# A change to a kernel

A Trainium2 kernel in Tile for eight cores. Each change is traced through the code before it is run; then its result is given, and at the end why.

## The inputs

From the reference program:

~~~python
D_MODEL = 1024
BATCH = 1
SEQ = 512
DEPTH = 1
MIX = D_MODEL // 2
GM_CHUNK = 128
GM_GROUPS = 4
GM_GW = MIX // GM_GROUPS
CONV_WIDTH = 4
LRU_BLOCKS = 8
LRU_BW = MIX // LRU_BLOCKS
LRU_C = 8.0
N_HEADS = 8
HEAD_DIM = MIX // N_HEADS
N_KV = 2
HPG = N_HEADS // N_KV
CMP_LEN = 32
CMP_STRIDE = 16
SLC_LEN = 64
SLC_TOPN = 8
WIN = 512
Q_BLOCK = 128
NSA_Q = N_HEADS * HEAD_DIM
NSA_KV = N_KV * HEAD_DIM
POOL_WINDOWS = (2, 4, 8, 16)
POOL_GROUPS = len(POOL_WINDOWS)
POOL_GW = MIX // POOL_GROUPS
N_BRANCH = 4
N_GROUPS = 4
EXPERTS_PER_GROUP = 4
N_EXPERTS = N_GROUPS * EXPERTS_PER_GROUP
EXPERT_TOPK = 2
D_EXPERT = D_MODEL // 2
EPS = 1e-6
NEG_INF = -1e30
FORCE_SCORE = 1e6
IN_SPLITS = (MIX, MIX, MIX, MIX, NSA_Q, 6 * NSA_KV, 3 * N_HEADS, MIX, N_BRANCH * D_MODEL)
N_IN = sum(IN_SPLITS)
kernel_name = 'hybrid_gated_mixers_hier_moe'
_gather_bg = jax.vmap(jax.vmap(_gather_blocks))
~~~

The reference program's inputs, by name, type and shape, before any split over the cores:

~~~text
x: bfloat16 [1, 512, 1024]
norm1_g: bfloat16 [1, 1024]
w_in: bfloat16 [1, 1024, 7960]
gm_norm_g: bfloat16 [1, 512]
gm_ws: bfloat16 [1, 4, 128, 128]
gm_b: bfloat16 [1, 4, 128]
conv_w: bfloat16 [1, 4, 512]
conv_b: bfloat16 [1, 512]
lru_wa: bfloat16 [1, 8, 64, 64]
lru_ba: bfloat16 [1, 512]
lru_wx: bfloat16 [1, 8, 64, 64]
lru_bx: bfloat16 [1, 512]
lru_lambda: bfloat16 [1, 512]
cmp_pe: bfloat16 [1, 2, 32, 64]
cmp_w1: bfloat16 [1, 2, 2, 2048, 64]
cmp_w2: bfloat16 [1, 2, 2, 64, 64]
pool_w: bfloat16 [1, 4, 128, 128]
pool_scale: bfloat16 [1, 512]
w_branch: bfloat16 [1, 4, 512, 1024]
w_out: bfloat16 [1, 1024, 1024]
norm2_g: bfloat16 [1, 1024]
router_w_group: bfloat16 [1, 1024, 4]
router_b_group: bfloat16 [1, 4]
router_w_expert: bfloat16 [1, 1024, 16]
router_b_expert: bfloat16 [1, 16]
moe_w_gate: bfloat16 [1, 16, 1024, 512]
moe_w_up: bfloat16 [1, 16, 1024, 512]
moe_w_down: bfloat16 [1, 16, 512, 1024]
final_norm_g: bfloat16 [1024]
~~~

## The kernel

This version passes the check below. Parts that the changes do not touch are left out, as marked.

~~~python
import ml_dtypes
import numpy as np
import concourse.bass as bass
from concourse import mybir
BF = mybir.dt.bfloat16
F16 = mybir.dt.float16
F32 = mybir.dt.float32
ACT = mybir.ActivationFunctionType
ALU = mybir.AluOpType
X = mybir.AxisListType.X
ALL = ("core_a", "core_b", "hbm")
QUAD = ("core_a", "core_b")
GROUPS = [list(range(8))]
EPS = 1e-6
NEG = -1e30
OFF = 1000.0
def input_shard_spec():
    return {
        "x": (None, ALL, None),
        "gm_norm_g": (None, ALL),
        "gm_ws": (None, QUAD, None, None),
        "gm_b": (None, QUAD, None),
# ... lines 23 to 35 left out
def const_tables():
    i = np.arange(128)
    eye = (i[:, None] == i[None, :]).astype(np.float32)
    diag = np.where(i[None, :] <= i[:, None], 0.0, NEG)
    t = (np.arange(4)[None, :, None] * 128 + i[:, None, None])
    n = np.arange(32)[None, None, :]
    cmask = np.where((16 * n + 31 <= t) & (n < 31), 0.0, NEG).reshape(128, 128)
    before = (i[:, None] < i[None, :]).astype(np.float32)
    upto = (i[:, None] <= i[None, :]).astype(np.float32)
    cb = np.concatenate([eye, diag, cmask, before, np.ones((128, 128)), upto], 1)
    iota = np.broadcast_to(i[None, :] - OFF, (128, 128))
    ch = np.concatenate([eye, iota], 1)
    pair = (i[:, None] % 64 == i[None, :] % 64).astype(np.float32)
    valid = (t[:, :, 0] >= 31).astype(np.float32)
    cf = np.concatenate([pair, valid], 1)
    pools = []
    for w in (2, 4, 8, 16):
        s, tt = i[:, None], i[None, :]
        inside = (s <= tt) & (s > tt - w)
        first = inside / np.minimum(tt + 1, w) - eye
        later = inside / w - eye
        corner = (s - 128 > tt - w) / w
        pools.append(np.concatenate([first, later, corner], 1))
    return (
        cb.astype(ml_dtypes.bfloat16),
        ch.astype(np.float16),
        cf.astype(np.float32),
        np.stack(pools).astype(np.float16),
    )
def kernel(tc, ins, outs):
    nc = tc.nc
    V, A, P, G, S = nc.vector, nc.scalar, nc.tensor, nc.gpsimd, nc.sync
    ins = {k: v[:] for k, v in ins.items()}
# ... lines 69 to 74 left out
    ET = mybir.EngineType
    SYNC = mybir.DependencyInfo(mybir.DependencyClass.Sync, mybir.DependencyReason.DATA)
# ... lines 77 to 79 left out
    ):
        def st(name, shape, dt, tag=None):
            return sb.tile(shape, dt, name=name, tag=tag or name)
        pending, issued = [], []
        def queue(dst, src):
            pending.append((dst, src))
        def pump(n, after=None, depth=800):
            for _ in range(min(n, len(pending))):
                dst, src = pending.pop(0)
                size = 1
                for d in dst.shape:
                    size *= d
                d = S.dma_start(out=dst, in_=src)
                if after is not None:
                    tc.add_manual_dep(d.ins, after.ins.name, SYNC, reason="pace the weight loads")
                ahead = size / 512
                for kb, prev in reversed(issued):
                    ahead += kb
                    if ahead > depth:
                        tc.add_manual_dep(d.ins, prev.ins.name, SYNC, reason="pace the weight loads")
                        break
                issued.append((size / 512, d))
        psp = tc.psum_pool(name="ps", bufs=1)
        psp_pool = psp.__enter__()
        def pt_(tag, shape, dt=F32):
            return psp_pool.tile(shape, dt, name="ps" + tag, tag=tag, bufs={"s": 4, "t": 1, "o": 1, "b": 2}[tag])
        x_sb = st("x_sb", [128, 512], BF)
        for h in range(2):
            S.dma_start(out=x_sb[64 * h : 64 * h + 64], in_=ins["x"][0, :, 512 * h : 512 * h + 512])
        pid = S.partition_id()
        cb = st("cb", [128, 768], BF)
        ch = st("ch", [128, 256], F16)
        cf = st("cf", [128, 132], F32)
        idb, dmask, cmask = cb[:, 0:128], cb[:, 128:256], cb[:, 256:384]
        before, ones, upto = cb[:, 384:512], cb[:, 512:640], cb[:, 640:768]
        idh, iota = ch[:, 0:128], ch[:, 128:256]
        pair, valid = cf[:, 0:128], cf[:, 128:132]
        idf = st("idf", [128, 128], F32)
        hc = st("hc", [128, 5], F32)
        V.memset(hc[:, 0:1], -0.5)
        V.memset(hc[:, 1:2], EPS)
        V.memset(hc[:, 2:4], 1.0)
        V.memset(hc[:, 4:5], EPS / 256)
        nhalf, epsc, epsu = hc[:, 0:1], hc[:, 1:2], hc[:, 4:5]
        A.activation(out=hc[:, 3:4], in_=hc[:, 2:3], func=ACT.Sqrt)
        A.dma_start(out=cf[:], in_=t_cf[:, :])
        def gain(name, src, eng):
            g = st(name, [128, 512], BF)
            for h in range(2):
                eng.dma_start(
                    out=g[64 * h : 64 * h + 64], in_=src[:, 512 * h : 512 * h + 512].to_broadcast([64, 512])
                )
            return g
        g1 = gain("g1", ins["norm1_g"], A)
        A.dma_start(out=ch[:], in_=t_ch[:, :])
        hi = slice(64, 128)
        rec = st("rec", [128, 515], F16)
        hid = st("hid", [128, 32], F16)
        vcD = st("vcD", [128, 4, 64], F16)
        prm = st("prm", [10, 128], BF)
        G.memset(rec[hi, 0:3], 0.0)
        G.memset(hid[:, 31:32], 0.0)
        G.memset(prm[:], 0.0)
        G.memset(vcD[:], 0.0)
        w1 = st("w1", [128, 32, 128], BF)
        V.memset(w1[0:64, :, 64:128], 0.0)
        V.memset(w1[64:128, :, 0:64], 0.0)
        win = ins["w_in"][0].rearrange("(k p) n -> p k n", p=128)
        wT = st("wT", [128, 8, 4, 2, 64], BF)
        wM = st("wM", [128, 8, 324], BF)
        wmg = st("wmg", [128, 8, 4, 128], BF)
        kvg = S.snap((pid // 4) * 64)
        c64 = S.snap(pid * 64)
        c128 = S.snap(pid * 128)
        def wload(dst, base, var, n):
            queue(dst, win[:, :, bass.ds(var + base, n)])
        wload(wT[:, :, 1, 0], 2048, c64, 64)
        wload(wT[:, :, 1, 1], 1536, c64, 64)
        wload(wT[:, :, 2, 0], 2560 + 256, kvg, 64)
        wload(wT[:, :, 2, 1], 2560 + 512, kvg, 64)
        pump(4, depth=9999)
        queue(cb[:], t_cb[:, :])
# ... lines 162 to 184 left out
        pw = st("pw", [128, 64], BF)
        queue(pw[:], ins["pool_w"][0, 0])
        gb = st("gb", [64, 128], BF)
        queue(gb[:], ins["gm_b"][0].to_broadcast([64, 128]))
        for n in (3, 1, 0, 2):
            wload(wmg[:, :, n], 3864 + 1024 * n, c128, 128)
        wb = st("wb", [128, 4, 4, 128], BF)
        for n in (3, 1, 0, 2):
            queue(wb[:, n], ins["w_branch"][0, n].rearrange("(p q) d -> p q d", q=4))
        n_mix = len(pending)
        wo = st("wo", [128, 8, 1024], BF)
        wov = ins["w_out"][0].rearrange("(k p) d -> p k d", p=128)
        for k in range(8):
            queue(wo[:, k : k + 1], wov[:, k : k + 1])
        n_out = len(pending) - n_mix
        g2 = st("g2", [128, 512], BF)
        g3 = st("g3", [128, 512], BF)
        for g, src in ((g2, ins["norm2_g"]), (g3, ins["final_norm_g"].unsqueeze(0))):
            for h in range(2):
                queue(g[64 * h : 64 * h + 64], src[:, 512 * h : 512 * h + 512].to_broadcast([64, 512]))
        wr = st("wr", [128, 8, 20], BF)
        queue(wr[:, :, 0:4], ins["router_w_group"][0].rearrange("(k p) g -> p k g", p=128))
        queue(wr[:, :, 4:20], ins["router_w_expert"][0].rearrange("(k p) g -> p k g", p=128))
        br = st("br", [64, 20], BF)
        queue(br[:, 0:4], ins["router_b_group"].to_broadcast([64, 4]))
        queue(br[:, 4:20], ins["router_b_expert"].to_broadcast([64, 16]))
        n_small = len(pending) - n_mix - n_out
        wg = st("wg", [128, 2, 8, 512], BF)
        wu = st("wu", [128, 2, 8, 512], BF)
# ... lines 214 to 216 left out
        for e in range(2):
            for w, nm in ((wg, "moe_w_gate"), (wu, "moe_w_up")):
                v = ins[nm][0, ev[e]].rearrange("o (k p) f -> p (o k) f", p=128)
                for k in range(0, 8, 2):
                    queue(w[:, e, k : k + 2], v[:, k : k + 2])
        for e in range(2):
            v = ins["moe_w_down"][0, ev[e]].rearrange("o (k p) f -> p (o k) f", p=128)
            for k in range(4):
                queue(wd[:, e, k : k + 1], v[:, k : k + 1])
        def rms(srcs, tag, tot, scale=1.0, hidden=None, up=1.0):
            sq = st("sq" + tag, [128, 512], F32, "sq")
            ss = st("ss" + tag, [128, len(srcs)], F32)
            w = 512 // len(srcs)
            for j, src in enumerate(srcs):
                A.activation(
                    out=sq[:, w * j : w * j + w], in_=src, func=ACT.Square, scale=scale, accum_out=ss[:, j : j + 1]
                )
            for j in range(len(srcs)):
                P.matmul(tot[:], pair, ss[:, j : j + 1], start=j == 0, stop=j == len(srcs) - 1)
            if hidden:
                hidden()
            rs = st("rs" + tag, [128, 2], F32)
            A.activation(out=rs[:, 0:1], in_=tot[:], func=ACT.Sqrt, scale=1.0 / 1024 / up**2, bias=epsc if up == 1.0 else epsu)
            V.reciprocal(rs[:, 1:2], rs[:, 0:1])
            return rs[:, 1:2]
        hn = st("hn", [128, 512], F16)
        rs1 = rms([x_sb[:]], "1", pt_("s", [128, 1]))
        V.scalar_tensor_tensor(hn[:], x_sb[:], rs1, g1[:], ALU.mult, ALU.mult)
        hp = pt_("s", [128, 4, 128], F16)
        for k in range(4):
            P.transpose(hp[:, k], hn[:, 128 * k : 128 * k + 128], idh)
        hT = st("hT", [128, 8, 64], F16)
        for j, nm in enumerate(("conv_b", "lru_ba", "lru_bx", "lru_lambda")):
            A.dma_start(out=prm[4 + j : 5 + j, 64:128], in_=ins[nm])
        A.dma_start(out=prm[0:4, 64:128], in_=ins["conv_w"][0])
        A.dma_start(out=prm[8:9, 0:64], in_=ins["gm_norm_g"])
        A.dma_start(out=prm[9:10, 0:64], in_=ins["pool_scale"])
        A.activation(out=hc[:, 3:4], in_=hc[:, 2:3], func=ACT.Softplus)
# ... lines 255 to 257 left out
        H = st("H", [128, 8, 8, 64], F16)
        with tc.collective(replica_groups=GROUPS, shared_outs=[H[:]], sems=2) as cc:
# ... lines 260 to 266 left out
            for j in range(2):
                cc.wait_inc(cc.sems[j], incs[j], acquire=[H[:, 4 * j : 4 * j + 4]])
        Hk = [H[:, k].rearrange("p r t -> p (r t)") for k in range(8)]
        warm = pt_("t", [128, 256])
        for k in range(14):
            P.matmul(warm[:], idh, ch[:], start=True, stop=True)
        pump(n_mix, after=ready)
        def proj(j, p=None, ks=range(8)):
            p = p or pt_("b", [128, 512])
            for k in ks:
                P.matmul(p[:], wT[:, k, j].rearrange("p a b -> p (a b)"), Hk[k], start=k == 0, stop=k == 7)
            return p
# ... lines 279 to 283 left out
        V.tensor_copy(out=qT[64:128], in_=qT[0:64])
        A.copy(out=rec[hi, 3:515], in_=pB[hi])
# ... lines 286 to 288 left out
        V.tensor_copy(out=lf[:], in_=prp[:])
        lb = st("lb", [128, 5], F32)
        V.tensor_scalar(lb[hi, 0:2], lf[hi, 5:7], 0.5, None, ALU.mult)
        A.activation(out=lb[hi, 2:3], in_=lf[hi, 7:8], func=ACT.Softplus, scale=-1.0)
# ... lines 293 to 300 left out
        A.activation(out=hc[:, 3:4], in_=hc[:, 2:3], func=ACT.Exp)
        proj(2, pC, range(4, 8))
        kT = st("kT", [128, 512], F16)
        V.tensor_copy(out=kT[:], in_=pC[:])
# ... lines 305 to 309 left out
        M = st("M", [128, 4, 324], F16)
        sS, pr, pT = {}, {}, {}
        def scores(i):
            n = 128 * (i + 1)
            sS[i] = [pt_("s", [128, 512]) for a in range(2)]
            for a in range(2):
                lo = slice(64 * a, 64 * a + 64)
                P.matmul(
                    sS[i][a][:, 0:n], qT[lo, 128 * i : n], kT[lo, 0:n], start=True, stop=False, skip_group_check=True
                )
            for a in range(2):
                P.matmul(sS[i][a][:, n - 128 : n], idb, dmask, start=False, stop=True, skip_group_check=True)
            for a in range(2):
                V.tensor_reduce(nmx[:, i, a : a + 1], sS[i][a][:, 0:n], X, ALU.max, negate=True)
        def expo(i):
            n = 128 * (i + 1)
            pr[i] = [sb.tile([128, 512], F16, name="pr%d" % a, bufs=2) for a in range(2)]
            for a in range(2):
                A.activation(
                    out=pr[i][a][:, 0:n], in_=sS[i][a][:, 0:n], func=ACT.Exp, bias=nmx[:, i, a : a + 1],
                    accum_out=rsum[:, i, 1 + a : 2 + a],
                )
        def gates(i):
            A.activation(out=gt[:, i], in_=M[:, i, 320:323], func=ACT.Tanh, scale=0.5)
        def weigh(i):
            n = 128 * (i + 1)
            V.reciprocal(coef[:, i, 1:3], rsum[:, i, 1:3])
            V.scalar_tensor_tensor(coef[:, i, 1:3], gt[:, i, 1:3], 1.0, coef[:, i, 1:3], ALU.add, ALU.mult)
            for a in range(2):
                V.tensor_scalar(pr[i][a][:, 0:n], pr[i][a][:, 0:n], coef[:, i, 1 + a : 2 + a], None, ALU.mult)
        def flip(i, eng):
            tp = pt_("t", [128, 2, 4, 128], F16)
            for a in range(2):
                for j in range(i + 1):
                    P.transpose(tp[:, a, j], pr[i][a][:, 128 * j : 128 * j + 128], idh)
            pT[i] = sb.tile([128, 2, 4, 128], F16, name="pT", bufs=2)
            (A.copy if eng is A else V.tensor_copy)(out=pT[i][:, :, 0 : i + 1], in_=tp[:, :, 0 : i + 1])
        P.matmul(yT[:], vcD[:, 0], Hk[0], start=True, stop=False, skip_group_check=True)
        def pv(i):
            for a in range(2):
                for j in range(i + 1):
                    P.matmul(
                        yT[:, 128 * i : 128 * i + 128], M[:, j, 64 * a : 64 * a + 64], pT[i][:, a, j],
                        start=False, stop=False, skip_group_check=True,
                    )
        def tokens(i, eng):
            p = pt_("b", [128, 324])
            for k in range(8):
                P.matmul(p[:, 0:323], Hk[k][:, 128 * i : 128 * i + 128], wM[:, k, 0:323], start=k == 0, stop=k == 7)
            (A.copy if eng is A else V.tensor_copy)(out=M[:, i, 0:323], in_=p[:, 0:323])
        tg = [st("tg%d" % n, [128, 512], F16) for n in range(4)]
        gate_ps = {}
        def branch_gate(n, tag="b", act=True):
            p = pt_(tag, [128, 512])
            for k in range(8):
                P.matmul(p[:], wmg[:, k, n], Hk[k], start=k == 0, stop=k == 7)
            gate_ps[n] = p
            if act:
                gate_tanh(n)
        def gate_tanh(n):
            A.activation(out=tg[n][:], in_=gate_ps[n][:], func=ACT.Tanh, scale=0.5)
        xcp = pt_("b", [128, 512])
# ... lines 372 to 374 left out
        A.activation(out=xc[hi], in_=xcp[hi], func=ACT.Identity, bias=lf[hi, 4:5])
# ... lines 376 to 381 left out
        P.matmul(rp[hi], wax[hi, 0], xc[hi], start=True, stop=True)
        P.matmul(ip[hi], wax[hi, 1], xc[hi], start=True, stop=True)
        tr, ti = st("tr", [128, 512], F32), st("ti", [128, 512], F32)
        A.activation(out=tr[hi], in_=rp[hi], func=ACT.Tanh, bias=lb[hi, 0:1], scale=0.5)
        A.activation(out=ti[hi], in_=ip[hi], func=ACT.Tanh, bias=lb[hi, 1:2], scale=0.5)
# ... lines 387 to 395 left out
        A.activation(out=la[hi], in_=tr[hi], func=ACT.Exp, bias=lb[hi, 3:4], scale=lb[hi, 3:4])
        A.activation(out=lt[hi], in_=tr[hi], func=ACT.Tanh, bias=lb[hi, 4:5], scale=lb[hi, 4:5])
        a2 = st("a2", [128, 512], F32)
# ... lines 399 to 411 left out
        pDv = pD[:].rearrange("p (n l) -> p n l", l=16)
        A.copy(out=kc[:, 0, 0:31], in_=pDv[:, 0:31])
        V.tensor_copy(out=kc[:, 1, 0:31], in_=pDv[:, 1:32])
        pv(1)
        flip(2, V)
        wsp = pt_("s", [128, 128], BF)
        P.transpose(wsp[:], ws[:], idb)
        wsT = st("wsT", [128, 128], BF)
        pep = pt_("s", [128, 32], BF)
        P.transpose(pep[:], per[:].rearrange("l c d -> l (c d)"), idb[0:32, 0:32])
        V.tensor_copy(out=kc[:, :, 31], in_=pep[:].rearrange("p (j l) -> p j l", j=2))
        V.tensor_tensor(wsT[:], wsp[:], upto, ALU.mult)
        V.tensor_copy(out=idf[:], in_=idh)
        tokens(3, V)
        pv(2)
        A.activation(out=a2[hi], in_=a2[hi], func=ACT.Sqrt)
        hq = pt_("s", [128, 512])
        for l in range(32):
            P.matmul(hq[:, 0:32], w1[:, l], kc[:, l // 16, :, l % 16], start=l == 0, stop=l == 31)
        pA = proj(0)
        hb = st("hb", [128, 1], F32)
        V.tensor_copy(out=hb[:], in_=hq[:, 31:32])
        A.activation(out=hid[:, 0:31], in_=hq[:, 0:31], func=ACT.Gelu_apprx_tanh, bias=hb[:])
# ... lines 435 to 437 left out
        A.activation(out=vg[:], in_=M[:, :, 128:192], func=ACT.Gelu_apprx_tanh)
# ... lines 439 to 450 left out
        V.tensor_copy(out=hid4[64:128], in_=hid[64:128].unsqueeze(1).to_broadcast([64, 4, 32]))
        V.tensor_copy(out=kcT[:], in_=kcp[0:64, 0:32])
# ... lines 453 to 461 left out
        with tc.collective(replica_groups=GROUPS, shared_outs=[vsa[:]], sems=1) as cc:
            inc = cc.remote_dma_broadcast_einops(vsa[:], vss[:], remote_sem=cc.sems[0], repeat="R p f -> S p R f")
            cc.wait_inc(cc.sems[0], inc, acquire=[vsa[:]])
        V.scalar_tensor_tensor(ti[hi], a2[hi], 0.5, ti[hi], ALU.mult, ALU.mult)
        pd = st("pd", [128, 512], F16)
        V.tensor_copy(out=pd[:], in_=pdp[:])
        ug = st("ug", [128, 512], F16)
        A.activation(out=ug[:], in_=pA[:], func=ACT.Gelu_apprx_tanh)
# ... lines 470 to 484 left out
        A.activation(out=cpr[:], in_=csb[:], func=ACT.Exp)
# ... lines 486 to 508 left out
        V.tensor_copy(out=cpt[:], in_=cptp[:])
# ... lines 510 to 518 left out
        def branch(n, tag, first=False, final=False):
            p = pt_(tag, [128, 512])
            for q in range(4):
                P.matmul(p[:], wb[:, n, q], Y[n][:, q], start=q == 0, stop=q == 3)
            if first:
                V.scalar_tensor_tensor(acc[:], tg[n][:], 1.0, p[:], ALU.add, ALU.mult)
            else:
                prod = sb.tile([128, 512], F32, name="prod", bufs=2)
                V.scalar_tensor_tensor(prod[:], tg[n][:], 1.0, p[:], ALU.add, ALU.mult)
                dst = mrg[:].rearrange("p s t -> p (s t)") if final else acc[:]
                last.append(V.tensor_tensor(dst, acc[:], prod[:], ALU.add))
        pump(n_out + n_small)
        pump(3)
        Y = [st("Y%d" % n, [128, 4, 512], F16) for n in range(4)]
        with tc.collective(replica_groups=GROUPS, shared_outs=[y[:] for y in Y], sems=4) as cc:
            incs = {}
            def send_y(n, src):
                incs[n] = cc.remote_dma_broadcast_einops(
                    Y[n][:], src, remote_sem=cc.sems[n], repeat="R (p q) f -> S (R p) q f", sizes=dict(q=4)
                )
# ... lines 539 to 545 left out
            V.scalar_tensor_tensor(
                mx[:], mxp[:].rearrange("p (i t) -> p i t", i=4), gmn,
                gb[:].unsqueeze(1).to_broadcast([64, 4, 128]), ALU.mult, ALU.add,
            )
            mixed = V.tensor_tensor(yab[0:64], mx[:].rearrange("p i t -> p (i t)"), ug[0:64], ALU.mult)
            send_y(0, yab[0:64])
            for n in (3, 1, 2, 0):
                cc.wait_inc(cc.sems[n], incs[n], acquire=[Y[n][:]])
        pump(5, after=mixed)
        branch(3, "b", first=True)
        branch(1, "b")
        branch_gate(0, "s")
        branch(2, "s")
        branch(0, "b", final=True)
        A.activation(out=hc[:, 3:4], in_=hc[:, 2:3], func=ACT.Sqrt)
        psp.__exit__(None, None, None)
        psp = tc.psum_pool(name="ps2", bufs=8, reuse_waits="tile")
        psp_pool = psp.__enter__()
        def ps(shape, dt=F32):
            return psp_pool.tile(shape, dt, name="psb", tag="b")
        def keep_warm(n):
            w = ps([128, 256])
            for _ in range(n):
                P.matmul(w[:], idh, ch[:], start=True, stop=True)
        MT = st("MT", [128, 8, 64], F16)
        with tc.collective(replica_groups=GROUPS, shared_outs=[MT[:]], sems=1) as cc:
            inc = cc.remote_dma_broadcast_einops(MT[:], mrg[:], remote_sem=cc.sems[0], rearrange="R p S f -> S p R f")
            cc.wait_inc(cc.sems[0], inc, acquire=[MT[:]])
        keep_warm(14)
        po = ps([128, 512])
        for h in range(2):
            r = slice(64 * h, 64 * h + 64)
            for rep in range(2):
                P.matmul(po[r], idb[r, r], x_sb[r], start=rep == 0, stop=False, skip_group_check=True)
        for k in range(8):
            for h in range(2):
                P.matmul(
                    po[64 * h : 64 * h + 64], MT[:, k], wo[:, k, 512 * h : 512 * h + 512],
                    start=False, stop=k == 7, skip_group_check=True,
                )
        pump(4, after=last[-1])
        hg = st("hg", [128, 512], F16)
        rs2 = rms([po[:]], "2", ps([128, 1]), 0.5, hidden=lambda: V.scalar_tensor_tensor(hg[:], po[:], 0.5 / 16, g2[:], ALU.mult, ALU.mult), up=16.0)
        A.activation(out=hc[:, 3:4], in_=hc[:, 2:3], func=ACT.Exp)
        tn = st("tn", [128, 512], F16)
        V.tensor_scalar(tn[:], hg[:], rs2, None, ALU.mult)
        T = st("T", [128, 4, 2, 512], F16, "wmg")
        C = st("C", [128, 4, 2], F32)
        taken = st("taken", [128, 4, 16], BF)
        with tc.collective(replica_groups=GROUPS, shared_outs=[T[:], C[:], taken[:]], sems=3) as cc:
            inc = 0
            for h in range(2):
                inc += cc.remote_dma_broadcast_einops(
                    T[:, :, h], tn[64 * h : 64 * h + 64], remote_sem=cc.sems[0],
                    repeat="R (p q) f -> S (R p) q f", sizes=dict(q=4),
                )
            ttp = ps([128, 4, 128], F16)
            for k in range(4):
                P.transpose(ttp[:, k], hg[:, 128 * k : 128 * k + 128], idh)
            tt = st("tt", [128, 4, 2, 64], F16)
            V.tensor_copy(out=tt[:].rearrange("p k h t -> p (k h t)"), in_=ttp[:].rearrange("p k t -> p (k t)"))
# ... lines 607 to 628 left out
            V.tensor_scalar(r1[:, 5:6], r1[:, 4:5], 1.0, r1[:, 2:3], ALU.add, ALU.mult)
            V.tensor_scalar(cm2[:], em[:], top[:, 1:2], r1[:, 4:5], ALU.is_equal, ALU.mult)
            V.reciprocal(r1[:, 6:7], r1[:, 5:6])
            V.tensor_tensor(cmb[:], cmb[:], cm2[:], ALU.add)
            gone = V.tensor_scalar(cmb[:], cmb[:], r1[:, 6:7], None, ALU.mult)
            inc2 = cc.remote_dma_broadcast_einops(
                C[:], cmb[:], remote_sem=cc.sems[1], rearrange="R (p q) (S e) -> S (R p) q e", sizes=dict(q=4, e=2)
            )
            picks = st("picks", [64, 16], BF)
            V.tensor_scalar(picks[:], cmb[:], 0.0, None, ALU.is_gt)
            inc3 = cc.remote_dma_broadcast_einops(
                taken[:], picks[:], remote_sem=cc.sems[2], repeat="R (p q) e -> S (R p) q e", sizes=dict(q=4)
            )
            cc.wait_inc(cc.sems[0], inc, acquire=[T[:]])
            cc.wait_inc(cc.sems[1], inc2, acquire=[C[:]])
            cc.wait_inc(cc.sems[2], inc3, acquire=[taken[:]])
        h2 = st("h2", [128, 512], F32, "a2")
        V.tensor_scalar(h2[:], po[:], 0.5, None, ALU.mult)
        pump(99, after=gone)
        keep_warm(18)
        msk = st("msk", [128, 4, 2], BF)
        V.tensor_scalar(msk[:], C[:], 0.0, None, ALU.is_gt)
        cw16 = st("cw16", [128, 4, 2], F16)
        pos = ps([128, 4, 2])
        P.matmul(
            pos[:].rearrange("p q e -> p (q e)"), before, msk[:].rearrange("p q e -> p (q e)"),
            start=True, stop=False, skip_group_check=True,
        )
        for j in range(3):
            P.matmul(
                pos[:, j + 1 : 4], ones, msk[:, j : j + 1].to_broadcast([128, 3 - j, 2]),
                start=False, stop=j == 2, skip_group_check=True,
            )
        pm = st("pm", [128, 4, 2], F16)
        V.scalar_tensor_tensor(pm[:], msk[:], -OFF, pos[:], ALU.mult, ALU.add)
        sel = st("sel", [128, 4, 2, 128], F16, "la")
        V.tensor_tensor(
            sel[:].rearrange("p q e s -> p (q e) s"), iota.unsqueeze(1).to_broadcast([128, 8, 128]),
            pm[:].rearrange("p q e -> p (q e)").unsqueeze(2).to_broadcast([128, 8, 128]), ALU.is_equal,
        )
        V.tensor_copy(out=cw16[:], in_=C[:])
        XT = st("XT", [128, 8, 2, 128], F16, "Y0")
        for k2 in range(4):
            p = ps([128, 2, 256])
            for kk in range(2):
                k = 2 * k2 + kk
                for q in range(4):
                    P.matmul(
                        p[:, kk], T[:, q, k // 4, 128 * (k % 4) : 128 * (k % 4) + 128],
                        sel[:, q].rearrange("p e s -> p (e s)"), start=q == 0, stop=q == 3,
                    )
            (V.tensor_copy if k2 % 2 else A.copy)(
                out=XT[:, 2 * k2 : 2 * k2 + 2].rearrange("p k e s -> p k (e s)"), in_=p[:]
            )
        selT = st("selT", [128, 2, 4, 128], F16, "tr")
        wsl = st("wsl", [128, 2], F32)
        wsp2 = ps([128, 2])
        for e in range(2):
            p = ps([128, 4, 128], F16)
# ... lines 688 to 695 left out
        cnt = st("cnt", [1, 1], mybir.dt.int32)
# ... lines 697 to 699 left out
        for e in range(2):
            pg, pu = ps([128, 4, 128]), ps([128, 4, 128])
            for f in range(4):
                for k in range(8):
                    P.matmul(pg[:, f], wg[:, e, k, 128 * f : 128 * f + 128], XT[:, k, e], start=k == 0, stop=k == 7)
            for f in range(4):
                for k in range(8):
                    P.matmul(pu[:, f], wu[:, e, k, 128 * f : 128 * f + 128], XT[:, k, e], start=k == 0, stop=k == 7)
            sg = sb.tile([128, 4, 128], F32, name="sg", bufs=2)
            A.activation(out=sg[:], in_=pg[:], func=ACT.Tanh, scale=0.5)
            V.scalar_tensor_tensor(sg[:], sg[:], 1.0, pg[:], ALU.add, ALU.mult)
            V.tensor_tensor(hd[:, e], sg[:], pu[:], ALU.mult)
        for e in range(2):
            for h in range(2):
                p = ps([128, 512])
                for f in range(4):
                    P.matmul(p[:], hd[:, e, f], wd[:, e, f, 512 * h : 512 * h + 512], start=f == 0, stop=f == 3)
                if h:
                    V.tensor_scalar(o[:, e, h], p[:], wsl[:, e : e + 1], None, ALU.mult)
                else:
                    A.mul(o[:, e, h], p[:], wsl[:, e : e + 1])
        O = st("O", [128, 2, 8, 256], BF, "H")
        op = [st("op%d" % c, [128, 2, 4, 256], BF, "Y%d" % (2 + c)) for c in range(2)]
        def overflow():
            full = ps([128, 4, 16])
            P.matmul(
                full[:].rearrange("p q e -> p (q e)"), before, taken[:].rearrange("p q e -> p (q e)"),
                start=True, stop=False, skip_group_check=True,
            )
            for j in range(3):
                P.matmul(
                    full[:, j + 1 : 4], ones, taken[:, j : j + 1].to_broadcast([128, 3 - j, 16]),
                    start=False, stop=j == 2, skip_group_check=True,
                )
            late = st("late", [128, 4, 16], BF)
            V.tensor_scalar(late[:], full[:], 128.0, None, ALU.is_ge)
            S.dma_start(out=lated[:, :].rearrange("(p q) e -> p q e", q=4), in_=late[:])
            mine = st("mine", [64, 16], BF)
            S.dma_start(out=mine[:], in_=lated[bass.ds(S.snap(pid * 64), 64), :])
            V.scalar_tensor_tensor(cmb[:], cmb[:], 0.5, mine[:], ALU.mult, ALU.mult)
            tnp = ps([128, 4, 128], F16)
            for k in range(4):
                P.transpose(tnp[:, k], tn[:, 128 * k : 128 * k + 128], idh)
            V.tensor_copy(out=tt[:].rearrange("p k h t -> p k (h t)"), in_=tnp[:])
            with tc.For_i(0, 16, 1) as e:
                for w, nm in ((wg, "moe_w_gate"), (wu, "moe_w_up"), (wd, "moe_w_down")):
                    S.dma_start(out=w[:, 0], in_=ins[nm][0, bass.ds(e, 1)].rearrange("o (k p) f -> p (o k) f", p=128))
                pg, pu = ps([64, 512]), ps([64, 512])
                for p, w in ((pg, wg), (pu, wu)):
                    for k in range(8):
                        P.matmul(p[:], tt[:, k % 4, k // 4], w[:, 0, k], start=k == 0, stop=k == 7)
                sg = st("sgo", [64, 512], F32, "sq")
                A.activation(out=sg[:], in_=pg[:], func=ACT.Tanh, scale=0.5)
                V.scalar_tensor_tensor(sg[:], sg[:], 1.0, pg[:], ALU.add, ALU.mult)
                V.tensor_tensor(sg[:], sg[:], pu[:], ALU.mult)
                ho = st("ho", [64, 512], BF, "tg0")
                V.tensor_scalar(ho[:], sg[:], cmb[:, 0:1], None, ALU.mult)
                V.tensor_copy(out=cm2[:, 0:15], in_=cmb[:, 1:16])
                V.tensor_copy(out=cmb[:, 0:15], in_=cm2[:, 0:15])
                hop = ps([128, 4, 64], BF)
                for f in range(4):
                    P.transpose(hop[:, f], ho[:, 128 * f : 128 * f + 128], idb[0:64, 0:64])
                hoT = st("hoT", [128, 4, 64], BF, "tg1")
                V.tensor_copy(out=hoT[:], in_=hop[:])
                p = ps([128, 512])
                for h in range(2):
                    for f in range(4):
                        P.matmul(
                            p[64 * h : 64 * h + 64], hoT[:, f], wd[:, 0, f, 512 * h : 512 * h + 512],
                            start=f == 0, stop=f == 3, skip_group_check=True,
                        )
                V.tensor_tensor(h2[:], h2[:], p[:], ALU.add)
        lated = nc.dram_tensor("lated", [512, 16], BF)
        with tc.collective(replica_groups=GROUPS, shared_outs=[O[:]], sems=2) as cc:
            incs = []
            for c in range(2):
                for q in range(4):
                    p = ps([128, 2, 256])
                    for h in range(2):
                        for e in range(2):
                            P.matmul(
                                p[:, h], selT[:, e, q], o[:, e, h, 256 * c : 256 * c + 256], start=e == 0, stop=e == 1
                            )
                    (V.tensor_copy if q % 2 else A.copy)(out=op[c][:, :, q], in_=p[:])
                incs.append(
                    sum(
                        cc.remote_dma_broadcast_einops(
                            O[64 * h : 64 * h + 64, c], op[c][:, h], remote_sem=cc.sems[c],
                            rearrange="R (S p) q f -> S (p q) R f",
                        )
                        for h in range(2)
                    )
                )
            most = nc.values_load(cnt[0:1, 0:1], min_val=0, max_val=512)
            with tc.If(most > 128):
                overflow()
            A.activation(out=hc[:, 3:4], in_=hc[:, 2:3], func=ACT.Sqrt)
            sums = []
            for c in range(2):
                p = ps([128, 256])
                P.matmul(p[:], idf, h2[:, 256 * c : 256 * c + 256], start=True, stop=False, skip_group_check=True)
                sums.append(p)
            fg = st("fg", [128, 2, 256], BF)
            def gained(c):
                V.tensor_tensor(fg[:, c], sums[c][:], g3[:, 256 * c : 256 * c + 256], ALU.mult)
            for c in range(2):
                cc.wait_inc(cc.sems[c], incs[c], acquire=[O[:, c]])
                for r in range(8):
                    P.matmul(sums[c][:], idb, O[:, c, r], start=False, stop=r == 7, skip_group_check=True)
                if c == 0:
                    gained(0)
        rs3 = rms([p[:] for p in sums], "3", ps([128, 1]), hidden=lambda: gained(1))
        F = st("F", [128, 2, 4, 2, 256], BF, "wT")
        rsq = st("rsq", [128, 4, 1], F32)
        with tc.collective(replica_groups=GROUPS, shared_outs=[F[:], rsq[:]], sems=3) as cc:
            incs = [
                sum(
                    cc.remote_dma_broadcast_einops(
                        F[:, c, :, h], fg[64 * h : 64 * h + 64, c], remote_sem=cc.sems[c],
                        repeat="R (p q) f -> S (R p) q f", sizes=dict(q=4),
                    )
                    for h in range(2)
                )
                for c in range(2)
            ]
            inc = cc.remote_dma_broadcast_einops(
                rsq[:], rs3[0:64], remote_sem=cc.sems[2], repeat="R (p q) f -> S (R p) q f", sizes=dict(q=4)
            )
            for c in range(2):
                cc.wait_inc(cc.sems[c], incs[c], acquire=[F[:, c]])
            cc.wait_inc(cc.sems[2], inc, acquire=[rsq[:]])
        ov = out[0].rearrange("(p q) (h c d) -> p q h c d", q=4, h=2, c=2)
        for c in range(2):
            for q in range(4):
                if q == 3 and c:
                    A.mul(F[:, c, q], F[:, c, q], rsq[:, q])
                else:
                    V.tensor_scalar(F[:, c, q], F[:, c, q], rsq[:, q], None, ALU.mult)
            for h in range(2):
                S.dma_start(out=ov[:, :, h, c], in_=F[:, c, :, h])
        psp.__exit__(None, None, None)
~~~

## The check

Each version is built for the chip and then run in the instruction-level simulator with its race detector on. The run must end, and the outputs must be finite and agree with the reference within bounds. A version can fail by a data race, a semaphore race, a deadlock, NaN or inf, wrong values, a read of memory that it has not written, or a refusal by the build. The simulator fills memory that was never written with NaN and refuses most reads of bytes that still belong to an earlier tile. Tile gives a tile its slot at its first write; tiles of one tag take their slots in the order in which the code first writes them, while other ready work may be reordered; a deadlock over slots is found when the kernel is built.

## Change 1, to the kernel above

~~~diff
--- before.py
+++ after.py
@@ -47,7 +47,8 @@
     ch = np.concatenate([eye, iota], 1)
     pair = (i[:, None] % 64 == i[None, :] % 64).astype(np.float32)
     valid = (t[:, :, 0] >= 31).astype(np.float32)
-    cf = np.concatenate([pair, valid], 1)
+    quad = (i[:, None] // 4 == i[None, :] // 4).astype(np.float32)
+    cf = np.concatenate([pair, valid, quad], 1)
     pools = []
     for w in (2, 4, 8, 16):
         s, tt = i[:, None], i[None, :]
@@ -109,12 +110,12 @@
         pid = S.partition_id()
         cb = st("cb", [128, 768], BF)
         ch = st("ch", [128, 256], F16)
-        cf = st("cf", [128, 132], F32)
+        cf = st("cf", [128, 260], F32)
         idb, dmask, cmask = cb[:, 0:128], cb[:, 128:256], cb[:, 256:384]
         before, ones, upto = cb[:, 384:512], cb[:, 512:640], cb[:, 640:768]
         idh, iota = ch[:, 0:128], ch[:, 128:256]
-        pair, valid = cf[:, 0:128], cf[:, 128:132]
-        idf = st("idf", [128, 128], F32)
+        pair, valid, quad = cf[:, 0:128], cf[:, 128:132], cf[:, 132:260]
+        perm = st("perm", [128, 2, 2, 128], F32)
         hc = st("hc", [128, 5], F32)
         V.memset(hc[:, 0:1], -0.5)
         V.memset(hc[:, 1:2], EPS)
@@ -141,6 +142,7 @@
         G.memset(hid[:, 31:32], 0.0)
         G.memset(prm[:], 0.0)
         G.memset(vcD[:], 0.0)
+        G.memset(perm[:], 0.0)
         w1 = st("w1", [128, 32, 128], BF)
         V.memset(w1[0:64, :, 64:128], 0.0)
         V.memset(w1[64:128, :, 0:64], 0.0)
@@ -198,10 +200,11 @@
             queue(wo[:, k : k + 1], wov[:, k : k + 1])
         n_out = len(pending) - n_mix
         g2 = st("g2", [128, 512], BF)
-        g3 = st("g3", [128, 512], BF)
-        for g, src in ((g2, ins["norm2_g"]), (g3, ins["final_norm_g"].unsqueeze(0))):
-            for h in range(2):
-                queue(g[64 * h : 64 * h + 64], src[:, 512 * h : 512 * h + 512].to_broadcast([64, 512]))
+        g3 = st("g3", [128, 256], BF)
+        for h in range(2):
+            queue(g2[64 * h : 64 * h + 64], ins["norm2_g"][:, 512 * h : 512 * h + 512].to_broadcast([64, 512]))
+        for c in range(4):
+            queue(g3[c:128:4], ins["final_norm_g"].unsqueeze(0)[:, 256 * c : 256 * c + 256].to_broadcast([32, 256]))
         wr = st("wr", [128, 8, 20], BF)
         queue(wr[:, :, 0:4], ins["router_w_group"][0].rearrange("(k p) g -> p k g", p=128))
         queue(wr[:, :, 4:20], ins["router_w_expert"][0].rearrange("(k p) g -> p k g", p=128))
@@ -223,16 +226,16 @@
             v = ins["moe_w_down"][0, ev[e]].rearrange("o (k p) f -> p (o k) f", p=128)
             for k in range(4):
                 queue(wd[:, e, k : k + 1], v[:, k : k + 1])
-        def rms(srcs, tag, tot, scale=1.0, hidden=None, up=1.0):
+        def rms(srcs, tag, tot, scale=1.0, hidden=None, up=1.0, pairs=pair):
             sq = st("sq" + tag, [128, 512], F32, "sq")
             ss = st("ss" + tag, [128, len(srcs)], F32)
-            w = 512 // len(srcs)
+            w = srcs[0].shape[1]
             for j, src in enumerate(srcs):
                 A.activation(
                     out=sq[:, w * j : w * j + w], in_=src, func=ACT.Square, scale=scale, accum_out=ss[:, j : j + 1]
                 )
             for j in range(len(srcs)):
-                P.matmul(tot[:], pair, ss[:, j : j + 1], start=j == 0, stop=j == len(srcs) - 1)
+                P.matmul(tot[:], pairs, ss[:, j : j + 1], start=j == 0, stop=j == len(srcs) - 1)
             if hidden:
                 hidden()
             rs = st("rs" + tag, [128, 2], F32)
@@ -421,7 +424,12 @@
         P.transpose(pep[:], per[:].rearrange("l c d -> l (c d)"), idb[0:32, 0:32])
         V.tensor_copy(out=kc[:, :, 31], in_=pep[:].rearrange("p (j l) -> p j l", j=2))
         V.tensor_tensor(wsT[:], wsp[:], upto, ALU.mult)
-        V.tensor_copy(out=idf[:], in_=idh)
+        for x in range(2):
+            for c in range(2):
+                V.tensor_copy(
+                    out=perm[:, x, c].rearrange("k (p q h c) -> k h p q c", q=2, h=2, c=2)[:, :, :, :, c],
+                    in_=idh.rearrange("k (h p x q) -> k h p x q", h=2, x=2, q=2)[:, :, :, x],
+                )
         tokens(3, V)
         pv(2)
         A.activation(out=a2[hi], in_=a2[hi], func=ACT.Sqrt)
@@ -559,10 +567,10 @@
         branch(0, "b", final=True)
         A.activation(out=hc[:, 3:4], in_=hc[:, 2:3], func=ACT.Sqrt)
         psp.__exit__(None, None, None)
-        psp = tc.psum_pool(name="ps2", bufs=8, reuse_waits="tile")
+        psp = tc.psum_pool(name="ps2", bufs=1, reuse_waits="tile")
         psp_pool = psp.__enter__()
-        def ps(shape, dt=F32):
-            return psp_pool.tile(shape, dt, name="psb", tag="b")
+        def ps(shape, dt=F32, tag="b"):
+            return psp_pool.tile(shape, dt, name="ps" + tag, tag=tag, bufs={"b": 6, "m": 2}[tag])
         def keep_warm(n):
             w = ps([128, 256])
             for _ in range(n):
@@ -587,6 +595,8 @@
         hg = st("hg", [128, 512], F16)
         rs2 = rms([po[:]], "2", ps([128, 1]), 0.5, hidden=lambda: V.scalar_tensor_tensor(hg[:], po[:], 0.5 / 16, g2[:], ALU.mult, ALU.mult), up=16.0)
         A.activation(out=hc[:, 3:4], in_=hc[:, 2:3], func=ACT.Exp)
+        h2 = st("h2", [128, 512], F32, "a2")
+        A.mul(h2[:], po[:], 0.5)
         tn = st("tn", [128, 512], F16)
         V.tensor_scalar(tn[:], hg[:], rs2, None, ALU.mult)
         T = st("T", [128, 4, 2, 512], F16, "wmg")
@@ -642,10 +652,17 @@
             cc.wait_inc(cc.sems[0], inc, acquire=[T[:]])
             cc.wait_inc(cc.sems[1], inc2, acquire=[C[:]])
             cc.wait_inc(cc.sems[2], inc3, acquire=[taken[:]])
-        h2 = st("h2", [128, 512], F32, "a2")
-        V.tensor_scalar(h2[:], po[:], 0.5, None, ALU.mult)
         pump(99, after=gone)
-        keep_warm(18)
+        sums = [ps([128, 256], tag="m") for x in range(2)]
+        def to_quarters(src, start):
+            for x in range(2):
+                for c in range(2):
+                    P.matmul(
+                        sums[x][:], perm[:, x, c], src[:, 256 * c : 256 * c + 256],
+                        start=start and c == 0, stop=False, skip_group_check=True,
+                    )
+        to_quarters(h2, True)
+        keep_warm(4)
         msk = st("msk", [128, 4, 2], BF)
         V.tensor_scalar(msk[:], C[:], 0.0, None, ALU.is_gt)
         cw16 = st("cw16", [128, 4, 2], F16)
@@ -662,13 +679,23 @@
         pm = st("pm", [128, 4, 2], F16)
         V.scalar_tensor_tensor(pm[:], msk[:], -OFF, pos[:], ALU.mult, ALU.add)
         sel = st("sel", [128, 4, 2, 128], F16, "la")
-        V.tensor_tensor(
-            sel[:].rearrange("p q e s -> p (q e) s"), iota.unsqueeze(1).to_broadcast([128, 8, 128]),
-            pm[:].rearrange("p q e -> p (q e)").unsqueeze(2).to_broadcast([128, 8, 128]), ALU.is_equal,
-        )
+        for q in range(4):
+            V.tensor_tensor(
+                sel[:, q], iota.unsqueeze(1).to_broadcast([128, 2, 128]),
+                pm[:, q].unsqueeze(2).to_broadcast([128, 2, 128]), ALU.is_equal,
+            )
         V.tensor_copy(out=cw16[:], in_=C[:])
         XT = st("XT", [128, 8, 2, 128], F16, "Y0")
-        for k2 in range(4):
+        first = [ps([128, 256]) for k in range(4)]
+        for q in range(4):
+            for k in range(4):
+                P.matmul(
+                    first[k][:], T[:, q, 0, 128 * k : 128 * k + 128], sel[:, q].rearrange("p e s -> p (e s)"),
+                    start=q == 0, stop=q == 3,
+                )
+        for k in range(4):
+            (V.tensor_copy if k % 2 else A.copy)(out=XT[:, k].rearrange("p e s -> p (e s)"), in_=first[k][:])
+        for k2 in range(2, 4):
             p = ps([128, 2, 256])
             for kk in range(2):
                 k = 2 * k2 + kk
@@ -709,17 +736,15 @@
             A.activation(out=sg[:], in_=pg[:], func=ACT.Tanh, scale=0.5)
             V.scalar_tensor_tensor(sg[:], sg[:], 1.0, pg[:], ALU.add, ALU.mult)
             V.tensor_tensor(hd[:, e], sg[:], pu[:], ALU.mult)
-        for e in range(2):
-            for h in range(2):
+        for h in range(2):
+            for e in range(2):
                 p = ps([128, 512])
                 for f in range(4):
                     P.matmul(p[:], hd[:, e, f], wd[:, e, f, 512 * h : 512 * h + 512], start=f == 0, stop=f == 3)
-                if h:
+                if e:
                     V.tensor_scalar(o[:, e, h], p[:], wsl[:, e : e + 1], None, ALU.mult)
                 else:
                     A.mul(o[:, e, h], p[:], wsl[:, e : e + 1])
-        O = st("O", [128, 2, 8, 256], BF, "H")
-        op = [st("op%d" % c, [128, 2, 4, 256], BF, "Y%d" % (2 + c)) for c in range(2)]
         def overflow():
             full = ps([128, 4, 16])
             P.matmul(
@@ -741,6 +766,8 @@
             for k in range(4):
                 P.transpose(tnp[:, k], tn[:, 128 * k : 128 * k + 128], idh)
             V.tensor_copy(out=tt[:].rearrange("p k h t -> p k (h t)"), in_=tnp[:])
+            ex = st("ex", [128, 512], F32, "tg2")
+            V.memset(ex[:], 0.0)
             with tc.For_i(0, 16, 1) as e:
                 for w, nm in ((wg, "moe_w_gate"), (wu, "moe_w_up"), (wd, "moe_w_down")):
                     S.dma_start(out=w[:, 0], in_=ins[nm][0, bass.ds(e, 1)].rearrange("o (k p) f -> p (o k) f", p=128))
@@ -768,73 +795,54 @@
                             p[64 * h : 64 * h + 64], hoT[:, f], wd[:, 0, f, 512 * h : 512 * h + 512],
                             start=f == 0, stop=f == 3, skip_group_check=True,
                         )
-                V.tensor_tensor(h2[:], h2[:], p[:], ALU.add)
+                V.tensor_tensor(ex[:], ex[:], p[:], ALU.add)
+            to_quarters(ex, False)
         lated = nc.dram_tensor("lated", [512, 16], BF)
-        with tc.collective(replica_groups=GROUPS, shared_outs=[O[:]], sems=2) as cc:
-            incs = []
-            for c in range(2):
-                for q in range(4):
-                    p = ps([128, 2, 256])
-                    for h in range(2):
+        most = nc.values_load(cnt[0:1, 0:1], min_val=0, max_val=512)
+        O = st("O", [128, 2, 8, 256], BF, "H")
+        op = [st("op%d" % x, [128, 2, 4, 256], BF, "Y%d" % (2 + x)) for x in range(2)]
+        fg = st("fg", [128, 2, 256], BF)
+        F = st("F", [128, 2, 2, 4, 256], BF, "wT")
+        with tc.collective(replica_groups=GROUPS, shared_outs=[O[:], F[:]], sems=4) as cc:
+            inco, incf = [], []
+            for x in range(2):
+                for h in range(2):
+                    for q in range(2):
+                        p = ps([128, 2, 256])
                         for e in range(2):
                             P.matmul(
-                                p[:, h], selT[:, e, q], o[:, e, h, 256 * c : 256 * c + 256], start=e == 0, stop=e == 1
+                                p[:].rearrange("p c f -> p (c f)"), selT[:, e, 2 * x + q], o[:, e, h],
+                                start=e == 0, stop=e == 1,
                             )
-                    (V.tensor_copy if q % 2 else A.copy)(out=op[c][:, :, q], in_=p[:])
-                incs.append(
-                    sum(
-                        cc.remote_dma_broadcast_einops(
-                            O[64 * h : 64 * h + 64, c], op[c][:, h], remote_sem=cc.sems[c],
-                            rearrange="R (S p) q f -> S (p q) R f",
-                        )
-                        for h in range(2)
+                        if x and h and q:
+                            A.copy(out=op[x][:, q, 2], in_=p[:, 0])
+                            V.tensor_copy(out=op[x][:, q, 3], in_=p[:, 1])
+                        else:
+                            (V.tensor_copy if q else A.copy)(out=op[x][:, q, 2 * h : 2 * h + 2], in_=p[:])
+                inco.append(
+                    cc.remote_dma_broadcast_einops(
+                        O[:, x], op[x][:].rearrange("p q c f -> p (q c) f"), remote_sem=cc.sems[x],
+                        rearrange="R (S p) m f -> S (p m) R f",
                     )
                 )
-            most = nc.values_load(cnt[0:1, 0:1], min_val=0, max_val=512)
             with tc.If(most > 128):
                 overflow()
             A.activation(out=hc[:, 3:4], in_=hc[:, 2:3], func=ACT.Sqrt)
-            sums = []
-            for c in range(2):
-                p = ps([128, 256])
-                P.matmul(p[:], idf, h2[:, 256 * c : 256 * c + 256], start=True, stop=False, skip_group_check=True)
-                sums.append(p)
-            fg = st("fg", [128, 2, 256], BF)
-            def gained(c):
-                V.tensor_tensor(fg[:, c], sums[c][:], g3[:, 256 * c : 256 * c + 256], ALU.mult)
-            for c in range(2):
-                cc.wait_inc(cc.sems[c], incs[c], acquire=[O[:, c]])
+            for x in range(2):
+                cc.wait_inc(cc.sems[x], inco[x], acquire=[O[:, x]])
                 for r in range(8):
-                    P.matmul(sums[c][:], idb, O[:, c, r], start=False, stop=r == 7, skip_group_check=True)
-                if c == 0:
-                    gained(0)
-        rs3 = rms([p[:] for p in sums], "3", ps([128, 1]), hidden=lambda: gained(1))
-        F = st("F", [128, 2, 4, 2, 256], BF, "wT")
-        rsq = st("rsq", [128, 4, 1], F32)
-        with tc.collective(replica_groups=GROUPS, shared_outs=[F[:], rsq[:]], sems=3) as cc:
-            incs = [
-                sum(
+                    P.matmul(sums[x][:], idb, O[:, x, r], start=False, stop=r == 7, skip_group_check=True)
+                rs3 = rms([sums[x][:]], "3%d" % x, ps([128, 1]), pairs=quad)
+                V.scalar_tensor_tensor(fg[:, x], sums[x][:], rs3, g3[:], ALU.mult, ALU.mult)
+                incf.append(
                     cc.remote_dma_broadcast_einops(
-                        F[:, c, :, h], fg[64 * h : 64 * h + 64, c], remote_sem=cc.sems[c],
-                        repeat="R (p q) f -> S (R p) q f", sizes=dict(q=4),
+                        F[:, x].rearrange("p q c f -> p (q c) f"), fg[:, x], remote_sem=cc.sems[2 + x],
+                        repeat="R (p m) f -> S (R p) m f", sizes=dict(m=8),
                     )
-                    for h in range(2)
-                )
-                for c in range(2)
-            ]
-            inc = cc.remote_dma_broadcast_einops(
-                rsq[:], rs3[0:64], remote_sem=cc.sems[2], repeat="R (p q) f -> S (R p) q f", sizes=dict(q=4)
-            )
-            for c in range(2):
-                cc.wait_inc(cc.sems[c], incs[c], acquire=[F[:, c]])
-            cc.wait_inc(cc.sems[2], inc, acquire=[rsq[:]])
-        ov = out[0].rearrange("(p q) (h c d) -> p q h c d", q=4, h=2, c=2)
-        for c in range(2):
-            for q in range(4):
-                if q == 3 and c:
-                    A.mul(F[:, c, q], F[:, c, q], rsq[:, q])
-                else:
-                    V.tensor_scalar(F[:, c, q], F[:, c, q], rsq[:, q], None, ALU.mult)
-            for h in range(2):
-                S.dma_start(out=ov[:, :, h, c], in_=F[:, c, :, h])
+                )
+            for x in range(2):
+                cc.wait_inc(cc.sems[2 + x], incf[x], acquire=[F[:, x]])
+        ov = out[0].rearrange("(p x q) d -> p x q d", x=2, q=2)
+        for x in range(2):
+            S.dma_start(out=ov[:, x], in_=F[:, x].rearrange("p q c f -> p q (c f)"))
         psp.__exit__(None, None, None)
~~~

### Trace

1. Hunks in order.
   - `cf` grows to 260 columns, adding `quad`; `idf` becomes `perm` [128,2,2,128] F32, zeroed by GpSimd.
   - `g3` becomes [128,256], loaded by four DMAs to rows `c:128:4`.
   - `rms` takes `pairs`, and its width comes from the source.
   - Four copies build `perm`.
   - PSUM pool ps2 has tags b (6) and m (2).
   - `h2` moves up and is written by ScalarE.
   - `sums` moves up and takes tag m, and `to_quarters` is new; `keep_warm(18)` becomes 4.
   - `sel` is built per q; `first` is four tiles.
   - The expert output loops swap h and e.
   - The overflow adds into `ex` (tag tg2).
   - The last two collectives merge: `O`, `F`, 4 semaphores, no `rsq`.

2. Does `perm` carry the right map? The input view `(h p x q)` gives source row k = 64h+4p+2x+q. The output view `(p q h c)` gives column m = 8p+4q+2h+c. Thus `sums[x][m, n]` = h2[64h+4p+2x+q, 256c+n]. First case x=0, c=0: k=0 to m=0, k=1 to m=4, k=4 to m=8, k=64 to m=2. Last case x=1, c=1: k=127 (h=1, p=15, q=1) to m=120+4+2+1=127. Both views are [128,2,16,2], three free dims with partition in dim 0. Entries not copied come from `G.memset(perm[:], 0.0)`, which Tile orders before the VectorE copies. The map closes as a permutation.

3. Does `g3` match? Row m holds quarter m % 4 = 2h+c, and `g3[c:128:4]` receives gain columns 256c to 256c+255. Four loads of 32 rows cover 128 rows. The partition step sits in dim 0, as the Trainium skill's SBUF and DMA pages require for partition movement. `n_small` is computed from `len(pending)`, so six loads instead of four shift no pump boundary; `pump(n_out + n_small)` still issues all of them.

4. Does `rms` total the right rows? A token's four quarters are rows 4j to 4j+3, exactly `i // 4`. `w = srcs[0].shape[1]` is 512, 512 and 256 on the three uses. `sq` columns 256 to 511 stay unwritten in the final use, but nothing reads them. The Square accumulator is `ss[:, 0:1]`, its product lands in [128,1], and the scale is still 1/1024. `rs3` is [128,1] F32, legal as a per-partition scalar.

5. PSUM sums. Six b plus two m is eight banks. `sums[x]` is 1 KiB in its own bank. In `to_quarters(h2, True)` c=0 clears the bits and writes all 128 partitions × 256 columns; c=1 adds. Every later write, `ex` or `idb` with `O`, has start=False and adds. No other tile uses that bank, so no foreign clear reaches it.

6. Can the six b slots deadlock? `po` is last read by `A.mul(h2[:], po[:], 0.5)`, which waits on nothing later, so `po` leaves early. Around the gather: `w`, `pos` and four `first` make six at most; `w` frees after its matmuls and `pos` after `pm`. The next `p` can take one of those two slots, and the copies of `first` into `XT` need only the finished matmuls. In the experts, two pairs `pg`/`pu` plus `wsp2` and a `p` make six. Overflow's loop holds `pg`, `pu`, `hop`, `p`. No holder needs a later slot for its release in the printed lines.

7. Is the `first` loop right? For k=0..3 the old `T[:, q, k // 4, ...]` had k//4=0, and the new code has 0. Four groups are open at once, each in its own bank, q=0 starting and q=3 stopping. `sel[:, q]` is [128,2,128], equal in shape to both broadcasts. k2=2,3 cover the other four chunks of `XT`.

8. `op` layout. `selT[:, e, 2 * x + q]` yields row P for token 4P+2x+q. `p` is [128,2,256], stored at quarters 2h, 2h+1. For x=h=q=1, ScalarE writes quarter 2 and VectorE quarter 3: disjoint in SBUF, but both read one PSUM bank. The skill's PSUM page calls simultaneous reads a collision; Tile serializes two engines on one bank of one tensor, which orders them. The send maps `(S p) m -> (p m)`: 8×16 source rows, row 8p+4q+quarter at the destination, matching step 2. `O[:, x]` is [128,8,256], with R as slot.

9. `F`: `(p m)` with m=8 goes to row 16R+p, index q*4+quarter. The output view `(p x q)` gives token 4p+2x+q, and [128,2,1024] matches on both sides. Scaling now precedes the send, so dropping `rsq` leaves no missing factor.

10. Merged collective: could `F` be written by a peer before its slot is free? `F` has tag wT, 8 KiB as before, and the readers of `wT` are the early `proj` calls. `F` is listed in `shared_outs`, so its readiness belongs to the same entry as that of `O`; `O` replaces `H`, whose readers end at `branch_gate(0, "s")`. Semaphores 0,1 count `O` halves and 2,3 count `F` halves, each with its own increment, so no wait can be met by another transfer. Both `O` sends precede every wait; F0 depends on O0 only, F1 on O1. No circle of cores arises.

11. Overflow. `ex` is zeroed before the loop, added to 16 times, then passed through the same permutation; its rows 64h+t match those of `h2`. Tag tg2 grows to 2 KiB, and `tg[2]` is last read in `branch(2, "s")`. The matmuls fall inside the If, before the `O` additions on the same tiles. The moved `values_load` reads `cnt`, created before the experts; the lines filling it are left out.

12. Space: `perm` adds 1.5 KiB, `cf` 0.5, `ex` 1, and `g3` gives back 0.5, about 2.5 KiB; the total cannot be formed. The only printed use of `idf` was replaced; left-out lines cannot be judged. The constant table's declaration is also left out.

13. No fault stands. The riskiest new access is peers writing `F` during the shared collective, closed by `shared_outs=[O[:], F[:]]` with separate semaphores `2 + x`. Next is the split read of one bank, closed by Tile's bank tracking. The forecast is a pass, with residual doubt in slots and left-out lines.

Verdict before the run: it passes the check (chance of passing: 77 in 100).

### Result

The version passed the check.

## Why change 1 passed

A near version read memory that it had not written, or went out of bounds:

~~~text
concourse.bass_interp.WorkerFailure: Worker process crashed during simulation: 1 (exit code 1), 2 (exit code 1), 3 (exit code 1), 4 (exit code 1), 5 (exit code 1), 6 (exit code 1), 7 (exit code 1), 8 (exit code 1)
Worker 1 raised ValueError: g3_152: access pattern [[1024, 32], [1, 1024]] at element offset 0, with 2-byte elements, spans bytes [0, 2048) of each partition, counted from the tensor's first byte there, but the tensor's bytes there are [0, 512). On trn2 a run past the end does not wrap into the next partition: it lands on whatever is allocated after the tensor in the same one. Keep the access inside the tensor, or allocate one tensor that covers the whole range
[cut]
~~~

From that version to this one:

~~~diff
--- before.py
+++ after.py
@@ -204,8 +204,6 @@
         for h in range(2):
             queue(g2[64 * h : 64 * h + 64], ins["norm2_g"][:, 512 * h : 512 * h + 512].to_broadcast([64, 512]))
-        queue(
-            g3[:].rearrange("(m c) f -> m c f", c=4),
-            ins["final_norm_g"].rearrange("(o c f) -> o c f", o=1, c=4).to_broadcast([32, 4, 256]),
-        )
+        for c in range(4):
+            queue(g3[c:128:4], ins["final_norm_g"].unsqueeze(0)[:, 256 * c : 256 * c + 256].to_broadcast([32, 256]))
         wr = st("wr", [128, 8, 20], BF)
         queue(wr[:, :, 0:4], ins["router_w_group"][0].rearrange("(k p) g -> p k g", p=128))
~~~

The place that broke in the near version is the new layout of `g3`, now [128, 256] with row m holding quarter m % 4 of the final gain. The load must reach every fourth partition. The passing lines do it with four transfers, `queue(g3[c:128:4], ...to_broadcast([32, 256]))`: partitions are stepped in dim 0 and each row takes 256 bf16 elements, 512 bytes.

The near version issued one transfer to `g3[:].rearrange("(m c) f -> m c f", c=4)`. There c is a later dim stepping one whole row. The message prints `[[1024, 32], [1, 1024]]`, spanning bytes [0, 2048) of each partition while the tensor has [0, 512). So c, folded with f into one run of 1024 elements, ran along the same partition and never reached the next one. The message says that such a run does not wrap into the next partition; the Trainium skill's SBUF and DMA pages give the rule behind it: partitions come from dim 0 alone.

The `F` pushes of the merged collective hold too. `F` takes `wT`'s 8 KiB, is named in `shared_outs`, and semaphores 2 and 3 each count one half. A wait declared with `cc.wait_inc` holds back this core's later accesses to its `acquire=` buffer, and declaring the wait for `O` half 0 stalls no engine by itself; the matmuls that read `O[:, 0]` are what wait for the count.

The trace in hindsight. The forecast was right. Step 3 decided it: 4 × 32 rows cover 128, with the partition step in dim 0. Step 3's "six loads instead of four" recounts as right: the old loop queued four for `g2` and `g3`, the new code queues 2 + 4 = 6, and `n_small` follows `len(pending)`. Step 6's "two pairs `pg`/`pu` plus `wsp2` and a `p` make six" recounts to 4 + 1 + 1 = 6. Steps 11 and 12 rested partly on left-out lines: filling `cnt`, declaring the table, total space. The pass settles the build's slots and space and the simulated run; whether the overflow arm ran is not shown, and the chip is not run.

To carry over. When a change interleaves a gain or table over partitions, check that each SBUF-side DMA pattern steps partitions in dim 0 only, and that its later dims stay within the tensor's bytes per partition.
